# A change to a kernel

A Trainium2 kernel in raw Bass. Each change is traced through the code before it is run; then its result is given, and at the end why.

## The inputs

From the reference program:

~~~python
D_MODEL = 1024
BATCH = 1
SEQ = 1024
DEPTH = 1
CHUNK = 64
N_META = 16
N_SB_HEADS = 8
SB_HEAD_DIM = 64
SB_WIDTH = N_SB_HEADS * SB_HEAD_DIM
CONV_CHANNELS = 512
CONV_KERNEL = 31
MIX_WIDTH = SB_WIDTH + CONV_CHANNELS
IN_COLS = 3 * SB_WIDTH + 2 * CONV_CHANNELS
D_FF = ((8 * D_MODEL // 3 + 255) // 256) * 256
QUERY_BLOCK = 128
EPS = 1e-6
kernel_name = "hybrid_stickbreak_conformer_conv_block"
_drawn_inputs = setup_inputs
def setup_inputs(seed: int = 0) -> dict:
    key = jax.random.key(seed)
    ks = jax.random.split(key, 16)
    f32 = jnp.float32
    nrm = lambda k, shape, s: jax.random.normal(k, shape, f32) * s
    return {
        "x": jax.random.normal(ks[0], (BATCH, SEQ, D_MODEL), f32),
        "meta_tokens": nrm(ks[1], (N_META, D_MODEL), 1.0),
        "mix_norm_g": 1.0 + nrm(ks[2], (DEPTH, D_MODEL), 0.02),
        "w_in": nrm(ks[3], (DEPTH, D_MODEL, IN_COLS), D_MODEL ** -0.5),
        "conv_dw_w": nrm(ks[4], (DEPTH, CONV_KERNEL, CONV_CHANNELS), CONV_KERNEL ** -0.5),
        "conv_dw_b": nrm(ks[5], (DEPTH, CONV_CHANNELS), 0.02),
        "conv_ln_g": 1.0 + nrm(ks[6], (DEPTH, CONV_CHANNELS), 0.02),
        "conv_ln_b": nrm(ks[7], (DEPTH, CONV_CHANNELS), 0.02),
        "w_out": nrm(ks[8], (DEPTH, MIX_WIDTH, D_MODEL), MIX_WIDTH ** -0.5),
        "ffn_norm_g": 1.0 + nrm(ks[9], (DEPTH, D_MODEL), 0.02),
        "w_gate": nrm(ks[10], (DEPTH, D_MODEL, D_FF), D_MODEL ** -0.5),
        "w_up": nrm(ks[11], (DEPTH, D_MODEL, D_FF), D_MODEL ** -0.5),
        "w_down": nrm(ks[12], (DEPTH, D_FF, D_MODEL), D_FF ** -0.5),
        "final_norm_g": 1.0 + nrm(ks[13], (D_MODEL,), 0.02),
    }
def setup_inputs(seed=0):
    import zlib
    import numpy as np
    out = dict(_drawn_inputs(seed))
    spreads = {}
    factors = {'mix_norm_g': 4.137,
     'conv_dw_b': 3.813,
     'conv_ln_g': 15.863,
     'conv_ln_b': 36.056,
     'ffn_norm_g': 4.37,
     'final_norm_g': 20.543}
    for name, (base, spread) in spreads.items():
        noise = np.random.default_rng([zlib.crc32(name.encode()), seed]).standard_normal(out[name].shape)
        drawn = base * np.exp(spread * noise) if base else spread * noise
        out[name] = __import__('jax').numpy.asarray(drawn.astype(out[name].dtype))
    for name, factor in factors.items():
        out[name] = (out[name] * factor).astype(out[name].dtype)
    return out
~~~

## The kernel

This version passes the check below. Parts that the changes do not touch are left out, as marked.

~~~python
import math
from contextlib import ExitStack
import concourse.bass as bass
from concourse import mybir
F32 = mybir.dt.float32
F32R = mybir.dt.float32r
BF16 = mybir.dt.bfloat16
ALU = mybir.AluOpType
ACT = mybir.ActivationFunctionType
P = 128
BANK = 512
PASSES = ((0, 0), (0, 1), (1, 0))
def hybrid_block(nc, x, meta_tokens, mix_norm_g, w_in, conv_dw_w, conv_dw_b, conv_ln_g, conv_ln_b,
                 w_out, ffn_norm_g, w_gate, w_up, w_down, final_norm_g, out, v_dram):
    D = x.shape[2]
    L = x.shape[1]
    META = meta_tokens.shape[0]
    T = META + L
    KD = D // P
    KH = KD // 2
    TILES = L // P
    CONV_K, CH = conv_dw_w.shape[1], conv_dw_w.shape[2]
    FF = w_gate.shape[2]
    CHUNKS = FF // P // 2
# ... lines 25 to 33 stand in the diff
    assert PAIRS == CH // P == 4 and TILES == 8 and KD == 8
    w_in_t = w_in[0].rearrange("(k p) c -> p k c", p=P)
    w_out_t = w_out[0].rearrange("(k p) c -> p k c", p=P)
# ... lines 37 to 39 left out
    Q0, K0, V0, CA0, CG0 = 0, SB, 2 * SB, 3 * SB, 3 * SB + CH
    W3 = 2 * (-(-T // 6))
    ALL_TOKENS = [(g * W3, min(W3, T - g * W3)) for g in range(3)]
    OUT_TOKENS = [(META + g * BANK, BANK) for g in range(L // BANK)]
    UNITS = [(0, 1), (0, 2), (0, 0), (1, 0), (0, 7), (1, 1), (1, 7), (1, 2),
             (0, 6), (0, 3), (1, 6), (1, 3), (0, 5), (0, 4), (1, 5), (1, 4)]
    assert sorted(UNITS) == [(h, i) for h in range(2) for i in range(TILES)]
    def width(i):
        return META + P * (i + 1)
    def z_chunks(i):
        w = width(i)
        n = -(-w // BANK)
# ... lines 52 to 58 stand in the diff
        for _, i in UNITS:
            c.append(c[-1] + len(f(i)))
        return c
    CZ, CT = counted(z_chunks), counted(t_banks)
    NZ, NT, NU, NG = CZ[-1], CT[-1], len(UNITS), 2
    assert CZ[2] == 2 and NT % 4 == 0
    FIRST_HALF = max(n for n, (_, i) in enumerate(UNITS) if i < TILES // 2)
# ... lines 66 to 70 left out
    PROJ = [(kind, g, 0) for kind, g in GROUPS[:6]] + [t for p in range(PAIRS) for t in groups_of(p)]
# ... lines 72 to 75 left out
    NP = CONV_K + 3
    ctx = ExitStack()
    with ctx:
        def sem(name):
            return ctx.enter_context(nc.semaphore(name))
# ... lines 81 to 88 left out
        HL = L // 2
        (hn_hi, hn_lo, wo_lo, wo_hi, wo_raw, t_hi, t_lo, ost, gfb, osq) = region(
            "region1", 2 * KD * T,
            [("hn_hi", [P, KD, T], F32R), ("hn_lo", [P, KD, T], F32R)],
            [("wo_lo", [P, KD, D], F32R), ("wo_hi", [P, KD, D], F32R)],
# ... lines 94 to 107 stand in the diff
             ("wd_lo", [P, 2, D], F32R), ("act_hi", [P, 2, L], F32R)],
            [("skip_2", [P, 3 * KD * HL], F32), ("act_f", [P, 2, L], F32), ("skip_3", [P, 2 * D], F32),
             ("wd_f", [P, 2, D], F32)])
        (wv_hi, wv_lo, mix) = region(
            "region3", KD * L,
            [("wv_hi", [P, KD, SB], F32R), ("wv_lo", [P, KD, SB], F32R)],
            [("mix", [P, TILES, KD, P], F32)])
# ... lines 115 to 127 left out
        def keep(name, shape, dt):
            return ctx.enter_context(nc.sbuf_tensor(name, shape, dt))
        raw = keep("raw", [P, 2, KD * P], F32)
        ones = keep("ones", [P, 1], F32)
        zeros = keep("zeros", [P, 1], F32)
        ident = keep("ident", [P, P], F32)
        ident_bf = keep("ident_bf", [P, P], BF16)
        mask_bf = keep("mask_bf", [P, P], BF16)
# ... lines 136 to 141 stand in the diff
        bn6 = keep("bn6", [P, 6], F32)
        bn2 = keep("bn2", [P, 2 * TILES], F32)
        ln_var = keep("ln_var", [P, TILES], F32)
        ln_rstd = keep("ln_rstd", [P, TILES], F32)
        ps = ctx.enter_context(nc.psum_tensor("ps", [P, 8, BANK], F32))
        PJ, Z, TB, PV = 0, 2, 4, 6
        def slot_of(of_a, of_b, n):
            s_ = SLOT[n]
            return of_a[:, s_, :, :] if s_ < 4 else of_b[:, s_ - 4, :, :]
        def w_hi_of(n):
            return slot_of(wa_hi, wb_hi, n)
        def w_lo_of(n):
# ... lines 154 to 159 left out
        par_loaded, g1_loaded, g2_loaded, gf_loaded = sem("par_loaded"), sem("g1_loaded"), sem("g2_loaded"), sem("gf_loaded")
        x_loaded = [sem(f"x_loaded{t}") for t in range(TILES + 1)]
        g1_spread, g1_copied = sem("g1_spread"), sem("g1_copied")
        wv_loaded, wvhi_done, wvlo_done = [sem(f"wv_loaded{j}") for j in range(4)], sem("wvhi_done"), sem("wvlo_done")
        consts, par_t, par_ready = sem("consts"), sem("par_t"), sem("par_ready")
        x_sumsq, x_var, x_rstd, xn_ready = sem("x_sumsq"), sem("x_var"), sem("x_rstd"), sem("xn_ready")
        xt_ready, xhi_ready, xlo_ready = sem("xt_ready"), sem("xhi_ready"), sem("xlo_ready")
        raw_loaded = [sem("raw_loaded0"), sem("raw_loaded1")]
        whi_done, wlo_done = sem("whi_done"), sem("wlo_done")
        v_ready, v_copied = sem("v_ready"), sem("v_copied")
        v_stored = [sem("v_stored0"), sem("v_stored1")]
# ... lines 171 to 180 stand in the diff
        wo_hi_s, wo_lo_s = sem("wo_hi_s"), sem("wo_lo_s")
        wo_ready, h_ready = sem("wo_ready"), sem("h_ready")
        xres_loaded = [sem("xres_loaded0"), sem("xres_loaded1")]
        h_sumsq, h_var, h_rstd, hn_ready = sem("h_sumsq"), sem("h_var"), sem("h_rstd"), sem("hn_ready")
        ht_ready, hf_ready, hhi_ready, hlo_ready = sem("ht_ready"), sem("hf_ready"), sem("hhi_ready"), sem("hlo_ready")
        t_summed, thi_ready, tlo_ready = sem("t_summed"), sem("thi_ready"), sem("tlo_ready")
        fw_loaded, fu_loaded, s_summed, fhi_done, flo_done = sem("fw_loaded"), sem("fu_loaded"), sem("s_summed"), sem("fhi_done"), sem("flo_done")
        wd_loaded, dhi_done, dlo_done = sem("wd_loaded"), sem("dhi_done"), sem("dlo_done")
        p_ready, c_copied, c_added = sem("p_ready"), sem("c_copied"), sem("c_added")
        silu_done, prod_done = sem("silu_done"), sem("prod_done")
        act_hi_s, act_lo_s, d_ready, d_added = sem("act_hi_s"), sem("act_lo_s"), sem("d_ready"), sem("d_added")
        o_sumsq, o_var, o_rstd, o_ready = sem("o_sumsq"), sem("o_var"), sem("o_rstd"), sem("o_ready")
        o_half = sem("o_half")
        o_stored = [sem(f"o_stored{n}") for n in range(4)]
        def past(n):
            return n + 1
        WO_AT = 6
        AHEAD = BUFS - 1
# ... lines 199 to 207 left out
        Z_BANKS = [(Z, Z + 1, PJ + 1)[m % 3] if m < 6 else (PJ, Z, Z + 1, PJ + 1)[(m - 6) % 4] for m in range(NZ)]
# ... lines 209 to 275 left out
        def _(sp):
# ... lines 277 to 290 left out
            def load_wv(j):
                sp.dma_start(wv_raw[:, 2 * j:2 * j + 2, :],
                             w_in_t[:, 2 * j:2 * j + 2, V0:V0 + SB]).then_inc(wv_loaded[j], 16)
            sp.dma_start(g1row[:, :], mix_norm_g[0:1, :]).then_inc(g1_loaded, 16)
# ... lines 295 to 303 left out
            for n, v in enumerate((conv_dw_b, conv_ln_g, conv_ln_b)):
# ... lines 305 to 308 left out
                j = nth_weight(kind, p)
                load_tile(j, j % 2, w_in_t, {"cg": CG0, "ca": CA0, "k": K0, "q": Q0}[kind] + P * p)
            for kind, p in WEIGHTS[:4]:
# ... lines 312 to 318 stand in the diff
            def pair_loads(p):
                more = p + 1 < PAIRS
                if more:
                    for kind, q in WEIGHTS[4 + 4 * p:6 + 4 * p]:
                        load_weight(kind, q)
# ... lines 324 to 335 stand in the diff
                    for kind, q in WEIGHTS[6 + 4 * p:8 + 4 * p]:
                        load_weight(kind, q)
# ... lines 338 to 343 stand in the diff
            for n in range(4):
                ks = slice(2 * n, 2 * n + 2)
                sp.dma_start(wo_raw[:, ks, :], w_out_t[:, ks, :]).then_inc(wo_loaded[n], 16)
            sp.dma_start(g2b[:, :], ffn_norm_g[0].partition_broadcast(P)).then_inc(g2_loaded, 16)
            def load_block(b):
# ... lines 349 to 353 left out
                src = (w_gate_t, w_up_t)[b % 2]
                f = 2 * (b // 2)
                sp.dma_start(raw_f, src[:, :, P * f:P * (f + 2)]).then_inc(fw_loaded, 16)
            load_block(0)
            sp.wait_ge(conv_step, past((CONV_K + 1) * PAIRS))
# ... lines 359 to 382 left out
            for dh in range(2):
                sp.wait_ge(o_ready, TILES + dh)
                cols = slice(dh * BANK, (dh + 1) * BANK)
# ... lines 386 to 391 left out
        def _(pool):
# ... lines 393 to 400 left out
            pool.affine_select(out=ident[:, :], in_=ident[:, :], compare_op=ALU.not_equal, fill=1.0,
                               base=0, pattern=[[-1, P]], channel_multiplier=1).then_inc(consts, 1)
            pool.affine_select(out=ident_bf[:, :], in_=ident_bf[:, :], compare_op=ALU.not_equal, fill=1.0,
                               base=0, pattern=[[-1, P]], channel_multiplier=1).then_inc(consts, 1)
            pool.affine_select(out=mask_bf[:, :], in_=mask_bf[:, :], compare_op=ALU.is_ge, fill=0.0,
                               base=0, pattern=[[1, P]], channel_multiplier=-1).then_inc(consts, 1)
            def root(src, v, dst, scale, ready, n, v_sem, r_sem):
# ... lines 408 to 410 left out
                rows = src.shape[0]
# ... lines 412 to 415 left out
            def lo(j, slot, dst, hi):
                pool.wait_ge(whi_done, j + 1)
                pool.tensor_tensor(dst, raw[:, slot, :], hi.bitcast(F32), ALU.subtract).then_inc(wlo_done, 1)
# ... lines 419 to 431 left out
            for kind, p in WEIGHTS[2:4]:
                lo_weight(kind, p)
# ... lines 434 to 444 stand in the diff
                pool.wait_ge(ln_agg, i + 1)
                pool.tensor_scalar(ln_var[:, i:i + 1], bn2[:, 2 * i + 1:2 * i + 2], 1.0, EPS, ALU.mult, ALU.add).then_inc(ln_var_s, 1)
# ... lines 447 to 451 left out
            def weight_lo(b, k):
# ... lines 453 to 456 left out
                src = {1: quarter(0, 0), 2: quarter(0, 1), 4: quarter(1, 1)}.get(k, w_f_of(n))
                pool.tensor_tensor(w_lo_of(n), src, w_hi_of(n).bitcast(F32), ALU.subtract).then_inc(flo_done, 1)
            ln_root(0)
            def up_first_lo(k):
                n = NTH[1, k]
                pool.wait_ge(fhi_done, HI_NTH[1, k] + 1)
                pool.tensor_tensor(w_lo_of(n), w_f_of(n), w_hi_of(n).bitcast(F32), ALU.subtract).then_inc(flo_done, 1)
            def weight_sum(b, k):
                n, s_ = NTH[b, k], SUM_OF[k]
                dst = w_f_of(n)
# ... lines 467 to 550 left out
        def _(act):
# ... lines 552 to 615 left out
            def sigmoid_gate(p, which):
                if p >= 2:
                    act.wait_ge(conv_step, past((CONV_K + 1) * (p - 1)))
                for g in which:
                    c0, n = ALL_TOKENS[g]
# ... lines 621 to 631 left out
            def split_hi(kind, g, p):
                c0, n = tok(kind, g)
                act.wait_ge(pj_ready, pj_count(kind, g, p))
                if g == 0:
                    act.wait_ge(z_ready, past(NZ * p))
                for h in range(2):
                    dst = kd[0:DH, h, 0, c0:c0 + n] if kind == "k" else qst[0:DH, h, g * BANK:(g + 1) * BANK]
                    act.activation(dst, ps[DH * h:DH * h + DH, pj_bank(kind, g), 0:n], ACT.Copy).then_inc(pj_hi, 1)
            def mix_hi(i, part):
                if i and part == 0:
                    act.wait_ge(ms_used, i)
                if i and part == 1:
                    act.wait_ge(wo_ready, 2 * i)
# ... lines 645 to 670 stand in the diff
                        m = CT[n] + b
                        act.wait_ge(t_ready, past(NT * p + m + 1))
                        act.wait_ge(pv_used, past(NT * p + max(m - 3, 0)))
# ... lines 674 to 687 stand in the diff
                for n in range(HELD_BACK, AHEAD):
                    sigmoids(n)
                for n in range(NU):
# ... lines 691 to 693 left out
                    if n + AHEAD < NU:
                        sigmoids(n + AHEAD)
                    if n > 1:
# ... lines 697 to 707 stand in the diff
                        act.activation(wo_hi[:, k, :], wo_raw[:, k, :], ACT.Copy).then_inc(wo_hi_s, 1)
                if p + 2 < PAIRS:
                    sigmoid_gate(p + 2, range(2))
                elif more:
                    for g in range(2):
# ... lines 713 to 719 stand in the diff
                act.wait_ge(ln_back, i + 1)
                for c in range(4):
                    act.activation(mix[:, i, 4 + c, :], ps[:, Z + 1, c * P:(c + 1) * P], ACT.Silu,
                                   bias=par[:, c, CONV_K + 2:CONV_K + 3],
# ... lines 724 to 730 left out
            def evac_h(i):
                c = slice((i % 4) * P, (i % 4 + 1) * P)
                act.wait_ge(ht_ready, i + 1)
                act.activation(hn2f[:, i // 4, :, c],
                               ps[:, TB:TB + 2, :].rearrange("p b (k t) -> p (b k) t", k=4), ACT.Copy).then_inc(hf_ready, 1)
# ... lines 736 to 742 left out
            def weight_hi(b, k):
# ... lines 744 to 746 left out
                if k in (1, 2, 4):
                    act.wait_ge(fw_loaded, 16 * (b + 1))
                    src = {1: quarter(0, 0), 2: quarter(0, 1), 4: quarter(1, 1)}[k]
                else:
                    act.wait_ge(s_summed, summed(b, SUM_OF[k]))
                    src = w_f_of(n)
# ... lines 753 to 869 left out
        def _(dve):
# ... lines 871 to 915 left out
            def split_lo(kind, g, p):
                c0, n = tok(kind, g)
                order = SPLIT.index((kind, g, p))
                for h in range(2):
                    dve.wait_ge(pj_hi, 2 * order + h + 1)
                    src = ps[DH * h:DH * h + DH, pj_bank(kind, g), 0:n]
                    if kind == "k":
                        dst, high = kd[0:DH, h, 1, c0:c0 + n], kd[0:DH, h, 0, c0:c0 + n]
                    else:
                        dst, high = qst[DH:2 * DH, h, g * BANK:(g + 1) * BANK], qst[0:DH, h, g * BANK:(g + 1) * BANK]
                    last = dve.tensor_tensor(dst, src, high.bitcast(F32), ALU.subtract)
                last.then_inc(pj_free_dve, 1)
            def tap(p, j):
                base = (CONV_K + 1) * p
# ... lines 930 to 944 left out
                else:
# ... lines 946 to 948 left out
                    dve.tensor_tensor(mix[:, :, bass.ds(4 + p, 1), :].rearrange("p i a t -> p i (a t)"),
                                      acc[:, 0, :].rearrange("p (i t) -> p i t", i=TILES),
                                      acc[:, 1, :].rearrange("p (i t) -> p i t", i=TILES), ALU.add).then_inc(conv_step, 1)
# ... lines 952 to 957 left out
            taps = [list(range(CONV_K + 1)) for _ in range(PAIRS)]
            some_taps(0, taps[0], 24)
            def w_out_lo(k):
                dve.wait_ge(wo_hi_s, k + 1)
                dve.tensor_tensor(wo_lo[:, k, :], wo_raw[:, k, :], wo_hi[:, k, :].bitcast(F32),
                                  ALU.subtract).then_inc(wo_lo_s, 1)
            def mix_lo(i, part):
                dve.wait_ge(ms_hi_s, ms_count(i, part))
# ... lines 966 to 979 stand in the diff
                    assert not now
                    for (kind, g), n in zip(GROUPS[6:10], (2, 3, 2, 2)):
# ... lines 982 to 988 left out
                        some_taps(p, now, n)
                    step_values(p)
# ... lines 991 to 997 stand in the diff
                        split_lo("q", 1, p)
                    if more and (n < 2 or n > 8):
                        some_taps(p + 1, ahead, 1)
                    elif not more:
# ... lines 1002 to 1013 stand in the diff
                pair(p, p + 1 < PAIRS)
            def ln_stats(i):
                dve.wait_ge(ln_t, i + 1)
                dve.bn_stats(bn6[:, :], ps[:, Z, :]).then_inc(ln_stat, 1)
                dve.wait_ge(ln_stat, i + 1)
                dve.bn_aggr(bn2[:, 2 * i:2 * i + 2], bn6[:, :]).then_inc(ln_agg, 1)
            def ln_normalise(i):
                dve.wait_ge(ln_rstd_s, i + 1)
                dve.wait_ge(ln_agg, i + 1)
                dve.tensor_scalar(mix[:, i, 4:8, :].rearrange("p k t -> p (k t)"), ps[:, Z, :],
                                  bn2[:, 2 * i:2 * i + 1], ln_rstd[:, i:i + 1], ALU.subtract, ALU.mult).then_inc(ln_norm, 1)
            def residual(i):
                dve.wait_ge(xres_loaded[i % 2], 16 * (i // 2 + 1))
                hrow = mix[:, i, :, :].rearrange("p k t -> p (k t)")
                for dh in range(2):
                    dve.wait_ge(wo_ready, 2 * i + dh + 1)
                    c = slice(dh * BANK, (dh + 1) * BANK)
                    dve.tensor_tensor(hrow[:, c], ps[:, (PJ, PV)[i % 2] + dh, :], hrow[:, c], ALU.add).then_inc(h_ready, 1)
# ... lines 1032 to 1202 left out
        def _(pe):
# ... lines 1204 to 1220 left out
            def project_v(b, part=slice(None)):
# ... lines 1222 to 1231 left out
                for n, (k, s, m) in list(enumerate(order))[part]:
# ... lines 1233 to 1236 left out
                    last = pe.matmul(ps[:, PV + b % 2, :], hn[s][:, k, c0:c0 + P], wv[m][:, k, :],
# ... lines 1238 to 1240 left out
            def transpose_par():
                pe.wait_ge(par_loaded, 64)
                for c in range(4):
                    last = pe.transpose(ps[:, PJ, c * NP:(c + 1) * NP], par_nat[:, c * P:(c + 1) * P], ident[0:NP, 0:NP])
# ... lines 1245 to 1256 left out
            def groups(which):
                for kind, g, p in which:
                    n_ = PROJ.index((kind, g, p))
                    bank = pj_bank(kind, g)
                    if g == 0:
                        pe.wait_ge(wlo_done, nth_weight(kind, p) + 1)
                    if n_ == 0:
                        pe.wait_ge(par_ready, 1)
                        pe.wait_ge(xlo_ready, TILES + 1)
                    earlier = [t for t in PROJ[:n_] if pj_bank(*t[:2]) == bank]
                    if earlier:
                        pe.wait_ge(*freed(*earlier[-1]))
                    for q in range(1, PAIRS):
                        if (kind, g, p) in groups_of(q)[:2]:
                            pe.wait_ge(z_free, past(NZ * (q - 1) + max(m + 1 for m in range(NZ) if Z_BANKS[m] == bank)))
                    slot = nth_weight(kind, p) % 2
                    c0, n = tok(kind, g)
                    w_, hn = (wp_hi, wp_lo), (hn_hi, hn_lo)
                    for k in range(KD):
                        for s, m in PASSES:
                            last = pe.matmul(ps[:, bank, 0:n], w_[s][:, slot, k, :], hn[m][:, k, c0:c0 + n],
                                             start=(k == 0 and s == m == 0), stop=(k == KD - 1 and s == 1))
                    last.then_inc(pj_ready, 1)
# ... lines 1280 to 1288 stand in the diff
                        pe.wait_ge(k_dup[0], 16 * (p + 1))
                    if width(i) > 2 * W3 and all(width(j) <= 2 * W3 for _, j in UNITS[:n]):
                        pe.wait_ge(k_dup[1], 16 * (p + 1))
                    if n == 0 or i >= 4 and all(j < 4 for _, j in UNITS[:n]):
                        pe.wait_ge(*freed("q", i // 4, p))
                    d0 = META + i * P
                    for c, (c0, cols, used) in enumerate(z_chunks(i)):
                        m = CZ[n] + c
                        if z_before(m):
                            pe.wait_ge(z_free, past(NZ * p + z_before(m)))
                        if m in (2, 6):
                            pe.wait_ge(*freed(*(todo[-2] if m == 2 else todo[-1])))
                        for part in range(2):
                            last = pe.matmul(ps[:, Z_BANKS[m], 0:cols], qst[:, h, i * P:(i + 1) * P],
                                             kd[:, h, part, c0:c0 + cols], start=(part == 0),
                                             stop=(part == 1 and c0 + used <= d0))
                        lo, hi = max(d0, c0), c0 + used
                        if hi > lo:
                            last = pe.matmul(ps[:, Z_BANKS[m], lo - c0:hi - c0], ident_bf[:, :],
                                             mask_bf[:, lo - d0:hi - d0], start=False, stop=True)
                        last.then_inc(z_ready, 1)
                def transpose_w(n, banks):
                    h, i = UNITS[n]
                    for b in banks:
# ... lines 1313 to 1319 stand in the diff
                                                gq[:, n % BUFS, kb * P:(kb + 1) * P], ident[:, :])
                        last.then_inc(t_ready, 1)
                def attend(n):
                    h, i = UNITS[n]
                    if n == 0:
# ... lines 1325 to 1338 stand in the diff
                groups(todo[-1:])
                for n in range(HELD_BACK, AHEAD - 1):
                    scores(n)
                for n in range(NU + 1):
                    if 0 < n and n + AHEAD < NU:
                        scores(n + AHEAD)
# ... lines 1345 to 1361 stand in the diff
            def ln_forward(i):
                if i == 0:
                    pe.wait_ge(conv_step, past((CONV_K + 1) * PAIRS))
                else:
                    pe.wait_ge(ln_norm, i)
                for c in range(4):
                    last = pe.transpose(ps[:, Z, c * P:(c + 1) * P], mix[:, i, 4 + c, :], ident[:, :])
                last.then_inc(ln_t, 1)
            def ln_backward(i):
                pe.wait_ge(ln_norm, i + 1)
                pe.wait_ge(ln_silu, 4 * i)
                for c in range(4):
                    last = pe.transpose(ps[:, Z + 1, c * P:(c + 1) * P], mix[:, i, 4 + c, :], ident[:, :])
                last.then_inc(ln_back, 1)
            def w_out_part(i, part):
                if i == 0:
                    pe.wait_ge(wo_lo_s, 4 * (part + 1))
                pe.wait_ge(ms_lo_s, ms_count(i, part))
                ms, wo = (ms_hi, ms_lo), (wo_hi, wo_lo)
                for dh in range(2):
                    if i >= 2 and part == 0:
                        pe.wait_ge(h_ready, 2 * (i - 2) + dh + 1)
                    for k in range(4):
                        for s, m in PASSES:
                            last = pe.matmul(ps[:, (PJ, PV)[i % 2] + dh, :], ms[s][:, part, k, :],
                                             wo[m][:, 4 * part + k, dh * BANK:(dh + 1) * BANK],
                                             start=(part == 0 and k == 0 and s == m == 0),
                                             stop=(part == 1 and k == 3 and s == 1))
                    if part:
                        last.then_inc(wo_ready, 1)
                if not part:
                    last.then_inc(ms_used, 1)
            def transpose_h(i):
                pe.wait_ge(hn_ready, i + 1)
                pe.wait_ge(hf_ready, i)
                for k in range(KD):
                    last = pe.transpose(ps[:, TB + k // 4, (k % 4) * P:(k % 4 + 1) * P],
                                        xn2[:, k * P:(k + 1) * P], ident[:, :])
                last.then_inc(ht_ready, 1)
# ... lines 1401 to 1408 stand in the diff
                bank = {1: x_, 6: x_, 7: x_, 4: x_, 5: y_, 2: z_, 3: w_}[k]
                tokens = {1: (b0_hi[:, 0:KH, :], b0_lo[:, 0:KH, :]), 2: (b0_hi[:, KH:KD, :], b0_lo[:, KH:KD, :]),
                          3: (b1_hi[:, :, :], b1_lo[:, :, :])}
                for t, of in enumerate((5, 6, 7, 4)):
                    tokens[of] = (t_hi[:, t, :, :], t_lo[:, t, :, :])
# ... lines 1414 to 1431 left out
                for j in range(KH):
                    for s, m in PASSES:
                        last = pe.matmul(ps[:, bank, :], w[s][:, j, :], tokens[k][m][:, j, :],
                                         start=(k not in (6, 7, 4) and j == 0 and s == m == 0),
                                         stop=(j == KH - 1 and s == 1), skip_group_check=(k in (1, 6, 7, 4)))
                last.then_inc(p_ready, 1)
# ... lines 1438 to 1440 left out
            def down(c):
# ... lines 1442 to 1444 left out
                for n in range(2 * TILES):
# ... lines 1446 to 1450 left out
                    for t in range(2):
                        for s, m in PASSES:
                            last = pe.matmul(ps[:, TB + n % 4, :], a[s][:, t, i * P:(i + 1) * P],
                                             w_[m][:, t, dh * BANK:(dh + 1) * BANK],
# ... lines 1455 to 1460 stand in the diff
                    ln_forward(i + 1)
                    w_out_part(i + 1, 0)
                    ln_backward(i + 1)
                w_out_part(i, 1)
# ... lines 1465 to 1501 left out
def kernel(**inputs):
# ... lines 1503 to 1507 left out
    for name in _INS:
        a = np.ascontiguousarray(inputs[name])
        arrays[f"in_{name}"] = a
        args.append(nc.dram_tensor(f"in_{name}", a.shape, mybir.dt.from_np(a.dtype), kind="ExternalInput").ap())
    x = inputs["x"]
# ... lines 1513 to 1519 stand in the diff
~~~

## The check

Each version is built for the chip and then run in the instruction-level simulator with its race detector on. The run must end, and the outputs must be finite and agree with the reference within bounds. A version can fail by a data race, a semaphore race, a deadlock, NaN or inf, wrong values, a read of memory that it has not written, or a refusal by the build. The simulator fills memory that was never written with NaN and refuses most reads of bytes that still belong to an earlier tile.

## Change 1, to the kernel above

~~~diff
--- before.py
+++ after.py
@@ -25,9 +25,9 @@
     SB = w_out.shape[1] - CH
     DH = 64
     PAIRS = SB // (2 * DH)
-    KB = T // P + 1
+    KB = T // P
     PAD = CONV_K - 1 - META
-    FRONT = P - META
+    IN_CORNER = P - META
     SCALE = 1.0 / math.sqrt(DH)
     BUFS = 5
     EPS = 1e-6
@@ -52,7 +52,7 @@
         c = max(2 * (-(-w // (2 * n))), 256)
         return [(a, min(c, max(w - a, 256)), min(c, w - a)) for a in range(0, w, c)]
     def t_banks(i):
-        nb = i + 2
+        nb = i + 1
         return [range(a, min(a + 4, nb)) for a in range(0, nb, 4)]
     def counted(f):
         c = [0]
@@ -94,14 +94,16 @@
             [("wo_raw", [P, KD, D], F32)],
             [("t_hi", [P, 4, KH, HL], F32R), ("t_lo", [P, 4, KH, HL], F32R)],
             [("ost", [P, 3, D], F32), ("gfb", [P, D], F32), ("osq", [P, D], F32)])
-        (xin, xnorm, xsq, g1b, g1row, ones_1, v_stage, wv_raw, qst, kd, gq, w_t, vs, vs_back, v_last, vs_of, b0_hi, b0_lo, b1_hi, b1_lo, hn2f,
+        (xin, xnorm, xsq, g1b, g1row, ones_1, v_stage, wv_raw, qst, kd, gq, w_t, vs, vs_back, v_last, vs_of, v_edge, vc, vc_back, vc_of, g_corner, corner_w, b0_hi, b0_lo, b1_hi, b1_lo, hn2f,
          skip_1, act_lo, wd_hi, wd_lo, act_hi, skip_2, act_f, skip_3, wd_f) = region(
             "region2", 5 * KD * HL,
             [("xin", [P, TILES + 1, D], F32), ("xnorm", [P, 2, D], F32), ("xsq", [P, D], F32), ("g1b", [P, D], F32),
              ("g1row", [1, D], F32), ("ones_1", [1, P], F32), ("v_stage", [P, 2, SB], F32), ("wv_raw", [P, KD, SB], F32)],
-            [("qst", [P, 2, L], F32R), ("kd", [P, 2, 2, T], F32R), ("gq", [P, BUFS, KB * P], F32),
+            [("qst", [P, 2, L], F32R), ("kd", [P, 2, 2, T], F32R), ("gq", [P, BUFS, T], F32),
              ("w_t", [P, 4, 4, P], F32), ("vs", [P, KB, P], F32), ("vs_back", [P, KB, P], F32),
-             ("v_last", [P, PAIRS, TILES], F32), ("vs_of", [P, KB, 2, P], F32)],
+             ("v_last", [P, PAIRS, TILES], F32), ("vs_of", [P, KB, 2, P], F32), ("v_edge", [P, PAIRS, TILES], F32),
+             ("vc", [P, 2, SB], F32), ("vc_back", [P, 2, SB], F32), ("vc_of", [P, PAIRS, 2, P], F32),
+             ("g_corner", [P, 2, P], F32), ("corner_w", [P, 2, 4, META], F32)],
             [("b0_hi", [P, KD, HL], F32R), ("b0_lo", [P, KD, HL], F32R), ("b1_hi", [P, KH, HL], F32R),
              ("b1_lo", [P, KH, HL], F32R), ("hn2f", [P, 2, KD, HL], F32)],
             [("skip_1", [P, 3 * KD * HL], F32), ("act_lo", [P, 2, L], F32R), ("wd_hi", [P, 2, D], F32R),
@@ -136,6 +138,8 @@
         par = keep("par", [P, 4, NP], F32)
         half = keep("half", [P, 1], F32)
         sumsq = keep("sumsq", [P, 3 * (TILES + 1)], F32)
+        own = keep("own", [P, 2, 4, META], F32)
+        own_tile = keep("own_tile", [P, 4, META], F32)
         sumsq_1 = keep("sumsq_1", [P, 2], F32)
         var = keep("var", [P, 3 * (TILES + 1)], F32)
         rstd = keep("rstd", [P, 3 * (TILES + 1)], F32)
@@ -171,10 +175,12 @@
         pj_ready, pj_free_dve, pj_free_act = sem("pj_ready"), sem("pj_free_dve"), sem("pj_free_act")
         pj_hi = sem("pj_hi")
         k_dup, v_loaded, v_zeroed = [sem("k_dup0"), sem("k_dup1")], sem("v_loaded"), sem("v_zeroed")
+        vc_loaded, vc_stepped, own_done = sem("vc_loaded"), sem("vc_stepped"), sem("own_done")
+        corner_copied, corner_ready, corner_spread, corner_used = sem("corner_copied"), sem("corner_ready"), sem("corner_spread"), sem("corner_used")
         v_stepped, last_loaded = sem("v_stepped"), sem("last_loaded")
         u_zeroed, conv_step = sem("u_zeroed"), sem("conv_step")
         z_ready, z_free, scanned = sem("z_ready"), sem("z_free"), sem("scanned")
-        front_zeroed, t_ready, t_copied, pv_used, pv_evac = sem("front_zeroed"), sem("t_ready"), sem("t_copied"), sem("pv_used"), sem("pv_evac")
+        t_ready, t_copied, pv_used, pv_evac = sem("t_ready"), sem("t_copied"), sem("pv_used"), sem("pv_evac")
         ln_t, ln_stat, ln_agg, ln_var_s, ln_rstd_s, ln_norm = sem("ln_t"), sem("ln_stat"), sem("ln_agg"), sem("ln_var_s"), sem("ln_rstd_s"), sem("ln_norm")
         ln_back, ln_silu, ms_hi_s, ms_lo_s, ms_used = sem("ln_back"), sem("ln_silu"), sem("ms_hi_s"), sem("ms_lo_s"), sem("ms_used")
         wo_loaded = [sem(f"wo_loaded{n}") for n in range(4)]
@@ -312,7 +318,7 @@
                 load_weight(kind, p)
             sp.wait_ge(v_stored[0], 16 * 5)
             sp.wait_ge(v_stored[1], 16 * 4)
-            sp.wait_ge(v_zeroed, 2)
+            sp.wait_ge(v_zeroed, 1)
             def copy_keys(p, g, cols):
                 sp.wait_ge(*freed("k", g, p))
                 sp.dma_start(kd[DH:2 * DH, :, :, cols].bitcast(F32), kd[0:DH, :, :, cols].bitcast(F32)).then_inc(k_dup[g - 1], 16)
@@ -324,12 +330,13 @@
                 else:
                     copy_keys(p, 1, slice(0, 2 * W3))
                 sp.wait_ge(pv_used, past(NT * p))
-                sp.dma_start(vs[FRONT:P, 0, :], v_dram[0:META, bass.ds(P * p, P)]).then_inc(v_loaded, 16)
-                sp.dma_start(vs[:, 1:KB, :], v_dram[META:T, bass.ds(P * p, P)].rearrange(
+                sp.dma_start(vs[:, :, :], v_dram[0:KB * P, bass.ds(P * p, P)].rearrange(
                     "(b p) c -> p b c", p=P)).then_inc(v_loaded, 16)
-                sp.dma_start(vs_back[FRONT + 1:P, 0, :], v_dram[0:META - 1, bass.ds(P * p, P)]).then_inc(v_loaded, 16)
-                sp.dma_start(vs_back[:, 1:KB, :], v_dram[META - 1:T - 1, bass.ds(P * p, P)].rearrange(
+                sp.dma_start(vs_back[1:P, 0, :], v_dram[0:P - 1, bass.ds(P * p, P)]).then_inc(v_loaded, 16)
+                sp.dma_start(vs_back[:, 1:KB, :], v_dram[P - 1:KB * P - 1, bass.ds(P * p, P)].rearrange(
                     "(b p) c -> p b c", p=P)).then_inc(v_loaded, 16)
+                sp.dma_start(v_edge[:, p, :], v_dram[0:KB * P, bass.ds(P * p, P)].rearrange(
+                    "(i t) c -> t c i", t=P)[P - 1], allow_slow_non_contiguous=True).then_inc(last_loaded, 16)
                 sp.dma_start(v_last[:, p, :], v_dram[META:T, bass.ds(P * p, P)].rearrange(
                     "(i t) c -> t c i", t=P)[P - 1], allow_slow_non_contiguous=True).then_inc(last_loaded, 16)
                 if more:
@@ -338,6 +345,13 @@
                 if more:
                     copy_keys(p, 1, slice(0, 2 * W3))
                 copy_keys(p, 2, slice(2 * W3, T))
+                if p == 0:
+                    for h in range(2):
+                        for j in range(4):
+                            rows = slice(DH * h + META * j, DH * h + META * (j + 1))
+                            for dst, back in ((vc, 0), (vc_back, 1)):
+                                src = v_dram[P - back:P - back + KB * P, :].rearrange("(b j t) c -> j t b c", b=2, j=4)
+                                sp.dma_start(dst[rows, :, :], src[j, 0:META]).then_inc(vc_loaded, 16)
             for p in range(PAIRS):
                 pair_loads(p)
             sp.wait_ge(*used_up("q", PAIRS - 1))
@@ -434,11 +448,21 @@
             pool.wait_ge(xlo_ready, TILES + 1)
             pool.wait_ge(v_stored[0], 16 * 5)
             pool.wait_ge(v_stored[1], 16 * 4)
-            pool.memset(vs[:, 0, :], 0.0).then_inc(v_zeroed, 1)
-            pool.memset(vs_back[:, 0, :], 0.0).then_inc(v_zeroed, 1)
+            pool.memset(vs_back[0:1, 0, :], 0.0).then_inc(v_zeroed, 1)
+            pool.memset(vc_of[:, :, :, :], 0.0).then_inc(v_zeroed, 1)
             for h in range(2):
                 pool.memset(vs_of[:, :, h, DH * (1 - h):DH * (1 - h) + DH], 0.0).then_inc(v_zeroed, 1)
-            pool.memset(gq[:, :, 0:FRONT], 0.0).then_inc(front_zeroed, 1)
+            pool.memset(own[:, :, :, :], 1.0).then_inc(own_done, 1)
+            pool.wait_ge(own_done, 1)
+            pool.affine_select(out=own[:, :, :, :].rearrange("p h i c -> p (h i) c"), in_=own[:, :, :, :].rearrange("p h i c -> p (h i) c"),
+                               compare_op=ALU.is_ge, fill=0.0, base=0, pattern=[[-META, 8], [0, META]],
+                               channel_multiplier=1).then_inc(own_done, 1)
+            pool.wait_ge(own_done, 2)
+            pool.affine_select(out=own[:, :, :, :].rearrange("p h i c -> p (h i) c"), in_=own[:, :, :, :].rearrange("p h i c -> p (h i) c"),
+                               compare_op=ALU.is_ge, fill=0.0, base=META - 1, pattern=[[META, 8], [0, META]],
+                               channel_multiplier=-1).then_inc(own_done, 1)
+            pool.wait_ge(own_done, 3)
+            pool.tensor_tensor(own_tile[:, :, :], own[:, 0, :, :], own[:, 1, :, :], ALU.add).then_inc(own_done, 1)
             for kind, p in WEIGHTS[4:]:
                 lo_weight(kind, p)
             def ln_root(i):
@@ -645,26 +669,42 @@
                 if part:
                     act.wait_ge(ln_silu, 4 * (i + 1))
                 act.activation(ms_hi[:, part, :, :], mix[:, i, 4 * part:4 * part + 4, :], ACT.Copy).then_inc(ms_hi_s, 1)
+            def evac_attention(p, g):
+                act.wait_ge(corner_used, 2 * p + g + 1)
+                if g == 0:
+                    act.wait_ge(last_loaded, 32 * (p + 1))
+                for i in range(4 * g, 4 * g + 4):
+                    for cols, last_key in ((slice(0, IN_CORNER), v_edge), (slice(IN_CORNER, P), v_last)):
+                        last = act.activation(mix[:, i, p, cols], ps[:, PV + g, (i % 4) * P + cols.start:(i % 4) * P + cols.stop],
+                                              ACT.Identity, bias=last_key[:, p, i:i + 1])
+                last.then_inc(pv_evac, 1)
             def pair(p, more):
                 if more:
                     sigmoid_gate(p + 1, range(2 if p else 0, 3))
+                    for g in range(2 if p else 0):
+                        evac_attention(p - 1, g)
                     hi_weight("k", p, used_up("cg", p + 1))
                     hi_weight("q", p, used_up("ca", p + 1))
                     for g in range(2):
                         split_hi("k", g, p)
                 split_hi("q", 0, p)
+                if not more:
+                    for g in range(2):
+                        evac_attention(p - 1, g)
                 split_hi("k", 2, p)
                 if more:
                     hi_weight(*WEIGHTS[6 + 4 * p], used_up("k", p))
                 def sigmoids(n):
                     h, i = UNITS[n]
                     act.wait_ge(t_ready, past(NT * p + (CT[n - AHEAD] if n >= BUFS else 0)))
+                    if p or n >= BUFS:
+                        act.wait_ge(corner_copied, NU * p + max(n - AHEAD, 0))
                     chunks = z_chunks(i)
                     for c, (c0, _, used) in enumerate(chunks):
                         m = CZ[n] + c
                         act.wait_ge(z_ready, past(NZ * p + m + 1))
                         zp = ps[:, Z_BANKS[m], 0:used]
-                        act.activation(gq[:, n % BUFS, FRONT + c0:FRONT + c0 + used], zp, ACT.Sigmoid,
+                        act.activation(gq[:, n % BUFS, c0:c0 + used], zp, ACT.Sigmoid,
                                        scale=-SCALE).then_inc(z_free, 1)
                 def copy_t(n):
                     for b, blocks in enumerate(t_banks(UNITS[n][1])):
@@ -674,14 +714,12 @@
                         c = len(blocks) * P
                         act.activation(w_t[:, m % 4, 0:len(blocks), :].rearrange("p b t -> p (b t)"),
                                        ps[:, TB + m % 2, 0:c], ACT.Copy).then_inc(t_copied, 1)
-                def evac_attention(g, n):
-                    act.wait_ge(pv_used, past(NT * p + CT[n + 1]))
-                    if g == 0:
-                        act.wait_ge(last_loaded, 16 * (p + 1))
-                    for i in range(4 * g, 4 * g + 4):
-                        last = act.activation(mix[:, i, p, :], ps[:, PV + g, (i % 4) * P:(i % 4 + 1) * P], ACT.Identity,
-                                              bias=v_last[:, p, i:i + 1])
-                    last.then_inc(pv_evac, 1)
+                    h, i = UNITS[n]
+                    if n == 0 and p:
+                        act.wait_ge(corner_ready, 2 * p)
+                    at = DH * h + META * (i % 4)
+                    act.activation(g_corner[:, i // 4, at:at + META], gq[:, n % BUFS, P * (i + 1):P * (i + 1) + META],
+                                   ACT.Copy).then_inc(corner_copied, 1)
                 for n in range(HELD_BACK):
                     sigmoids(n)
                 split_hi("q", 1, p)
@@ -697,11 +735,10 @@
                         copy_t(n)
                     if n == 2 and more:
                         hi_weight(*WEIGHTS[7 + 4 * p], used_up("q", p))
-                    if n == FIRST_HALF + 2:
-                        evac_attention(0, FIRST_HALF)
-                        if not more:
-                            act.wait_ge(pv_evac, past(NG * PAIRS - 1))
-                            mix_hi(0, 0)
+                    if n == NU - 1 and not more:
+                        evac_attention(p, 0)
+                        act.wait_ge(pv_evac, past(NG * PAIRS - 1))
+                        mix_hi(0, 0)
                     if not more and WO_AT <= n < WO_AT + KD:
                         k = n - WO_AT
                         act.wait_ge(wo_loaded[k // 2], 16)
@@ -713,7 +750,7 @@
                         split_hi("k", g, p + 1)
                 else:
                     mix_hi(1, 0)
-                evac_attention(1, NU - 1)
+                    evac_attention(p, 1)
             for p in range(PAIRS):
                 pair(p, p + 1 < PAIRS)
             def ln_silu_of(i):
@@ -966,14 +1003,31 @@
                 dve.tensor_tensor(ms_lo[:, part, :, :], mix[:, i, 4 * part:4 * part + 4, :],
                                   ms_hi[:, part, :, :].bitcast(F32), ALU.subtract).then_inc(ms_lo_s, 1)
             def step_values(p):
-                dve.wait_ge(v_loaded, 64 * (p + 1))
+                dve.wait_ge(v_loaded, 48 * (p + 1))
                 for h in range(2):
                     dh = slice(DH * h, DH * h + DH)
                     dve.tensor_tensor(vs_of[:, :, h, dh], vs_back[:, :, dh], vs[:, :, dh], ALU.subtract).then_inc(v_stepped, 1)
+            def spread(p, b):
+                if p == b == 0:
+                    dve.wait_ge(own_done, 4)
+                    dve.wait_ge(vc_loaded, 16 * 16)
+                    dve.wait_ge(v_zeroed, 4)
+                    for h in range(2):
+                        rows = slice(DH * h, DH * h + DH)
+                        for q in range(2):
+                            of = [t[rows, q, :].rearrange("r (p c) -> r p c", p=PAIRS)[:, :, rows] for t in (vc_back, vc)]
+                            dve.tensor_tensor(vc_of[rows, :, q, rows], of[0], of[1], ALU.subtract).then_inc(vc_stepped, 1)
+                if p:
+                    dve.wait_ge(corner_used, 2 * (p - 1) + b + 1)
+                dve.wait_ge(corner_ready, 2 * p + b + 1)
+                corner = ps[:, Z + 1, P * b + IN_CORNER:P * (b + 1)].unsqueeze(1).to_broadcast([P, 4, META])
+                dve.tensor_tensor(corner_w[:, b, :, :], corner, own_tile[:, :, :], ALU.mult).then_inc(corner_spread, 1)
             def pair(p, more):
                 now, ahead = taps[p], taps[p + 1] if more else None
                 if more:
                     some_taps(p, now, len(now) - 8)
+                    if p:
+                        spread(p - 1, 1)
                     for g, n in zip(range(3), (3, 3, 2)):
                         glu(g, p + 1)
                         some_taps(p, now, n)
@@ -991,7 +1045,7 @@
                 for n, (h, i) in enumerate(UNITS):
                     w = width(i)
                     dve.wait_ge(z_free, past(NZ * p + CZ[n + 1]))
-                    gates = gq[:, n % BUFS, FRONT:FRONT + w][:, ::-1]
+                    gates = gq[:, n % BUFS, 0:w][:, ::-1]
                     dve.tensor_tensor_scan(out=gates, data0=gates, data1=ones_row(w),
                                            initial=1.0, op0=ALU.mult, op1=ALU.mult).then_inc(scanned, 1)
                     if n == HELD_BACK - 1:
@@ -1002,12 +1056,15 @@
                         some_taps(p, now, 1)
                     if not more and n >= WO_AT + 6:
                         w_out_lo(n - WO_AT - 6)
-                    if not more and n == NU - 2:
-                        mix_lo(0, 0)
                 assert more or not now
+                spread(p, 0)
                 if p + 2 == PAIRS:
                     for g in range(2):
                         split_lo("k", g, p + 1)
+                    spread(p, 1)
+                if not more:
+                    mix_lo(0, 0)
+                    spread(p, 1)
             def ones_row(w):
                 return ones[:, 0:1].broadcast_to([P, w])
             for p in range(PAIRS):
@@ -1280,9 +1337,23 @@
             groups(PROJ[:6])
             for b in range(TILES - 2, TILES + 1):
                 project_v(b)
+            def transpose_corner(p, b):
+                pe.wait_ge(z_free, past(NZ * (p + 1)))
+                pe.wait_ge(corner_copied, NU * p + (NU if b else FIRST_HALF + 1))
+                pe.transpose(ps[:, Z + 1, P * b:P * (b + 1)], g_corner[:, b, :], ident[:, :]).then_inc(corner_ready, 1)
+            def attend_corner(p, b):
+                if p == b == 0:
+                    pe.wait_ge(vc_stepped, 4)
+                pe.wait_ge(corner_spread, 2 * p + b + 1)
+                out_of = ps[:, PV + b, :].rearrange("p (i t) -> p i t", i=4)[:, :, IN_CORNER:P]
+                pe.matmul(out_of, vc_of[:, p, b, :], corner_w[:, b, :, :], start=False, stop=True,
+                          skip_group_check=True).then_inc(corner_used, 1)
             def pair(p, behind):
                 todo = groups_of(p)
-                groups(todo[2:-1])
+                groups(todo[2:3])
+                for b in range(2 if p else 0):
+                    attend_corner(p - 1, b)
+                groups(todo[3:-1])
                 def scores(n):
                     h, i = UNITS[n]
                     if n == 0:
@@ -1313,7 +1384,6 @@
                         m = CT[n] + b
                         if b == 0:
                             pe.wait_ge(scanned, NU * p + n + 1)
-                            pe.wait_ge(front_zeroed, 1)
                         pe.wait_ge(t_copied, past(NT * p + max(m - 1, 0)))
                         for j, kb in enumerate(t_banks(i)[b]):
                             last = pe.transpose(ps[:, TB + m % 2, j * P:(j + 1) * P],
@@ -1325,14 +1395,14 @@
                         pe.wait_ge(pv_evac, past(NG * p))
                         pe.wait_ge(v_stepped, 2 * (p + 1))
                         pe.wait_ge(v_zeroed, 4)
-                    ends = [n_ for n_, u in enumerate(UNITS) if u[1] // 4 == i // 4]
+                    first = min(n_ for n_, u in enumerate(UNITS) if u[1] // 4 == i // 4)
                     for b, blocks in enumerate(t_banks(i)):
                         m = CT[n] + b
                         pe.wait_ge(t_copied, past(NT * p + m + 1))
                         for j, kb in enumerate(blocks):
                             last = pe.matmul(ps[:, PV + i // 4, (i % 4) * P:(i % 4 + 1) * P],
-                                             vs_of[:, kb, h, :], w_t[:, m % 4, j, :], start=(kb == 0 and n == ends[0]),
-                                             stop=(kb == i + 1 and n == ends[-1]), skip_group_check=True)
+                                             vs_of[:, kb, h, :], w_t[:, m % 4, j, :], start=(kb == 0 and n == first),
+                                             stop=False, skip_group_check=True)
                         last.then_inc(pv_used, 1)
                 for n in range(HELD_BACK):
                     scores(n)
@@ -1345,17 +1415,20 @@
                     if n < NU:
                         nb = len(t_banks(UNITS[n][1]))
                         if n != 1:
-                            transpose_w(n, range(min(2, nb)))
+                            transpose_w(n, range(nb))
                     if n == 0:
                         scores(AHEAD - 1)
                         transpose_w(1, range(len(t_banks(UNITS[1][1]))))
                         scores(AHEAD)
                     if n in behind:
                         behind[n]()
+                    if n == NU - 3:
+                        transpose_corner(p, 0)
                     if n:
                         attend(n - 1)
-                    if n < NU and n != 1:
-                        transpose_w(n, range(2, nb))
+                    if n == NU - 2 and p == PAIRS - 1:
+                        attend_corner(p, 0)
+                transpose_corner(p, 1)
             groups(groups_of(0)[:2])
             for p in range(PAIRS - 1):
                 pair(p, {NU - 1: lambda: groups(groups_of(p + 1)[:1]), NU: lambda: groups(groups_of(p + 1)[1:2])})
@@ -1401,8 +1474,6 @@
             def first_tile():
                 pe.wait_ge(z_free, past(NZ * PAIRS))
                 ln_forward(0)
-                w_out_part(0, 0)
-                ln_backward(0)
             def product(b, k):
                 n = NTH[b, k]
                 x_, y_, z_, w_ = banks(b)
@@ -1455,6 +1526,9 @@
                                              start=(t == 0 and s == m == 0), stop=(t == 1 and s == 1))
                     last.then_inc(d_ready, 1)
             pair(PAIRS - 1, {NU: first_tile})
+            w_out_part(0, 0)
+            attend_corner(PAIRS - 1, 1)
+            ln_backward(0)
             pe.wait_ge(pv_evac, past(NG * PAIRS))
             for i in range(TILES):
                 if i + 1 < TILES:
@@ -1513,7 +1587,7 @@
     out = nc.dram_tensor("out", x.shape, F32, kind="ExternalOutput").ap()
     tokens = x.shape[1] + inputs["meta_tokens"].shape[0]
     width = inputs["w_out"].shape[1] - inputs["conv_dw_w"].shape[2]
-    v_dram = nc.dram_tensor("v_dram", (tokens, width), F32).ap()
+    v_dram = nc.dram_tensor("v_dram", (tokens + P, width), F32).ap()
     hybrid_block(nc, *args, out, v_dram)
     r = run_bass_kernel_spmd(nc, [arrays], core_ids=[0])
     return r.results[0]["out"]
~~~

### Trace

1. Hunks in order.
 - KB goes from T//P+1 = 9 to 8. FRONT becomes IN_CORNER = 112. `t_banks` uses nb = i+1.
 - region2's second layout shrinks `gq`, `vs`, `vs_back` and `vs_of`, and adds `v_edge`, `vc`, `vc_back`, `vc_of`, `g_corner` and `corner_w`.
 - New kept tensors are `own` and `own_tile`.
 - New semaphores are vc_loaded, vc_stepped, own_done and corner_copied/ready/spread/used. front_zeroed is removed.
 - SP: new `vs`/`vs_back`/`v_edge`/`vc` loads, and v_zeroed wait 1.
 - Pool: new memsets and the `own` mask.
 - ACT: `evac_attention` moved, with two biases; the corner copy is added in `copy_t`.
 - DVE: `spread`, and `mix_lo(0, 0)` moved.
 - PE: `transpose_corner` and `attend_corner`; `w_out_part(0, 0)` moved out of `first_tile`.
 - v_dram gains P rows.

2. Algebra. The tile's keys number 16+128(i+1). Blocks 0..i cover 128(i+1) of them, leaving 16 corner keys. Query t stands at 16+128i+t. For t < 112 every corner key lies past the query, its gate is 1, and the sum telescopes to row 128i+127. That row is `v_edge`, used for `slice(0, IN_CORNER)`. For t >= 112 the corner product plus `v_last` is used. The two pieces agree.

3. DRAM bounds. `vc` reads v_dram[128:1152], but `src[j, 0:META]` touches at most row 128+512+384+15 = 1039, which is written. `vc_back` ends at row 1038. The padding rows are only spanned by the view. `vs_back[0:1, 0]` is zeroed by Pool and the load fills rows 1..127. No unwritten row is read.

4. Load counts. `v_loaded` gets three DMAs per pair, matching 48*(p+1). `last_loaded` gets two, matching 32*(p+1). `vc_loaded` gets 2*4*2 = 16 DMAs, matching 16*16. The Pool increments of v_zeroed are 2 + 2 = 4, and SP needs the first only for row 0 of `vs_back`. The counts hold.

5. Mask. The two selects keep p-16q >= 0 and 15+16q-p >= 0, so q = p//16. Adding halves gives i = (p//16)%4. `g_corner` places a unit at 64h+16(i%4), the same row order as `vc`. own_done steps 1, 2, 3, 4 are waited in turn.

6. Space in region2, declared as `5 * KD * HL` = 5*8*512 = 20480 words per partition (81920 bytes). Second layout, in words:
 - qst 2*1024 = 2048; kd 2*2*1040 = 4160, total 6208
 - gq 5*1040 = 5200, total 11408
 - w_t 4*4*128 = 2048, total 13456
 - vs 1024 and vs_back 1024, total 15504
 - v_last 32, total 15536
 - vs_of 8*2*128 = 2048, total 17584
 - v_edge 32, total 17616
 - vc 2*512 = 1024, total 18640; vc_back 1024, total 19664
 - vc_of 4*2*128 = 1024, total 20688
 - g_corner 256, total 20944
 - corner_w 2*4*16 = 128, total 21072.

 That is 84288 bytes, 2368 bytes more than declared.

7. Is the declared size really a limit, and is the sum read correctly? The old layout gives 2048+4160+5760+2048+1152+1152+32+2304 = 18656, which fits. The third layout gives 4096+4096+2048+2048+8192 = 20480 exactly. The fourth gives 12288+4*2048 = 20480 exactly. Region1 (16640) and region3 (8192) are likewise filled exactly by their largest layouts, and the `skip_1` fillers show that members are laid end to end. So `vc_of` crosses the end, and `g_corner` and `corner_w` lie wholly beyond it. The body of `region` is left out. With an explicit size argument, a size check or a view past the base tensor stops the build. If neither exists, the three tensors fall on whatever follows region2.

8. PSUM accumulation. `start` is set only on each bank's first unit (n = 0 for bank PV, n = 4 for PV+1). Every later column is overwritten and its bit set, and the corner matmul with start=False then adds on set bits. `corner_used` precedes evacuation. This part is sound.

9. Deadlock for the last pair. PE at n = 14 waits for spread(3,0), which DVE runs after scan 15. Scan 15 needs z_free of unit 15, whose scores PE issued at n = 11. `w_out_lo` needs wo_hi_s from ACT iterations 6 to 9. ACT's `evac_attention(p, 0)` at n = 15 needs corner_used 7, which comes from that PE step. The chain is acyclic. Where `copy_t(0)` and `copy_t(1)` are called is left out, so sigmoids(5)'s wait on corner_copied 1 cannot be traced fully.

10. Bank Z+1. `spread(p, 0)` reads columns 112..127 while `transpose_corner(p, 1)` writes columns 128..255 of the same bank, on all quadrants. The transpose waits for z_free and for corner_copied NU*(p+1), which ACT raises after t_ready of unit 15; that follows scan 15, not the spread. For p < 3, PE's `attend_corner(p, 0)`, the first waiter on corner_spread, comes after the transpose. No printed line orders the two. The Trainium skill's page "PSUM — Partial Sum Buffer" says that two engines in one bank and quadrant collide even at different columns. For p = 3 the attend at n = 14 does order them. This is a second fault, possible for p = 0..2.

11. Reuse of Z+1 by the next pair's scores: `attend_corner(p-1, 1)` is issued before `scores`, and its corner_spread wait covers the DVE read. `g_corner` reuse is held by `corner_ready, 2 * p`.

12. Ranking. The overflow of region2 is arithmetic and is met while the kernel is being constructed. The unordered use of bank Z+1 comes only at run time. The forecast is a refusal by the build for lack of room in region2, with a bank race as the next candidate if `region` does not check its size.

Verdict before the run: the build refuses it (chance of passing: 7 in 100).

### Result

The version failed with a data race.

~~~text
PsumBankConflict: PSUM bank conflict (core 0): PE WRITE(ps) and the earlier DVE READ(ps) both use PSUM bank 3, partitions 0-31, and nothing orders them: the earlier instruction is DVE instruction #114 and engine PE is only synchronized with DVE instructions through #108.
Prior Instruction I-3418 : DVE TensorTensor wait:S[corner_ready]>=1 out=[dt.float32@corner_w_set:[[128, 128], [1, 64]]] in=[dt.float32@ps_set+1648:[[4096, 128], [0, 4], [1, 16]], dt.float32@own_tile_set:[[64, 128], [1, 64]]] op=AluOpType.mult  update:S[corner_spread]++1
Current Instruction I-6184 :  PE Matmult wait:S[corner_copied]>=16 out=[dt.float32@ps_set+1664:[[4096, 128], [1, 128]]] in=[dt.float32@ident_set:[[128, 128], [1, 128]], dt.float32@g_corner_set+128:[[256, 128], [1, 128]]] start_tensor_calc=True stop_tensor_calc=True is_transpose=True tile_size=(128, 128) tile_position=(0, 0)  update:S[corner_ready]++1
~~~

## Trying a fix

Step 10: `transpose_corner(p, 1)` (I-6184, DVE synchronized only through #108) meets the #114 read of `spread(p, 0)` (I-3418) in bank 3. It needs `corner_spread` at 2p+1. Separately, deferred `evac_attention` may leave the next pair's `last_loaded` increments unordered; here SP first awaits the earlier ones.

~~~diff
--- before.py
+++ after.py
@@ -336,4 +336,6 @@
                 sp.dma_start(vs_back[:, 1:KB, :], v_dram[P - 1:KB * P - 1, bass.ds(P * p, P)].rearrange(
                     "(b p) c -> p b c", p=P)).then_inc(v_loaded, 16)
+                if p:
+                    sp.wait_ge(last_loaded, 32 * p)
                 sp.dma_start(v_edge[:, p, :], v_dram[0:KB * P, bass.ds(P * p, P)].rearrange(
                     "(i t) c -> t c i", t=P)[P - 1], allow_slow_non_contiguous=True).then_inc(last_loaded, 16)
@@ -1341,4 +1343,6 @@
                 pe.wait_ge(z_free, past(NZ * (p + 1)))
                 pe.wait_ge(corner_copied, NU * p + (NU if b else FIRST_HALF + 1))
+                if b:
+                    pe.wait_ge(corner_spread, 2 * p + 1)
                 pe.transpose(ps[:, Z + 1, P * b:P * (b + 1)], g_corner[:, b, :], ident[:, :]).then_inc(corner_ready, 1)
             def attend_corner(p, b):
~~~

Each `spread` adds one to `corner_spread`, so 2p+1 proves the first corner was read before PE rewrites the bank. `spread(p, 0)` needs only the scans, the first transpose and an older `corner_used`, so no cycle forms. SP waits only for its own earlier DMAs. Room in region2 evidently did not stop the build. The remaining risk is a later race over banks or semaphores whose lines are left out. Chance of passing: 77 in 100.

The patched version read memory that it had not written, or went out of bounds.

~~~text
RuntimeError: Attempt to read data for sbuf tensor vc_of (id: 36) accessed memory that's potentially conflicting with
  - mix (line 86, 
~~~

### A second try, on top of the first

The PSUM conflict is gone and a fault it hid shows, the one steps 6 and 7 foresaw. The message, cut after "line 86, ", says a read of `vc_of` conflicts with `mix`. Region2 holds 5*8*512 = 20480 words, but `vc_of` runs from 19664 to 20688 and `g_corner` and `corner_w` reach 21072; the likely neighbour is region3 with `mix`. The lines adding those tensors set it off. A repair must save 592 words. Half of `vc` and `vc_back` is never used: the rows of half h are read only at the 64 columns of head h in each pair. Storing just those makes each 512 words and the total 20048. The loads must then pick these columns, one DMA per q to keep patterns at three dimensions, giving 32 DMAs. Widening region2 would lean on unseen free room.

~~~diff
--- before.py
+++ after.py
@@ -103,5 +103,5 @@
              ("w_t", [P, 4, 4, P], F32), ("vs", [P, KB, P], F32), ("vs_back", [P, KB, P], F32),
              ("v_last", [P, PAIRS, TILES], F32), ("vs_of", [P, KB, 2, P], F32), ("v_edge", [P, PAIRS, TILES], F32),
-             ("vc", [P, 2, SB], F32), ("vc_back", [P, 2, SB], F32), ("vc_of", [P, PAIRS, 2, P], F32),
+             ("vc", [P, 2, PAIRS * DH], F32), ("vc_back", [P, 2, PAIRS * DH], F32), ("vc_of", [P, PAIRS, 2, P], F32),
              ("g_corner", [P, 2, P], F32), ("corner_w", [P, 2, 4, META], F32)],
             [("b0_hi", [P, KD, HL], F32R), ("b0_lo", [P, KD, HL], F32R), ("b1_hi", [P, KH, HL], F32R),
@@ -353,6 +353,9 @@
                             rows = slice(DH * h + META * j, DH * h + META * (j + 1))
                             for dst, back in ((vc, 0), (vc_back, 1)):
-                                src = v_dram[P - back:P - back + KB * P, :].rearrange("(b j t) c -> j t b c", b=2, j=4)
-                                sp.dma_start(dst[rows, :, :], src[j, 0:META]).then_inc(vc_loaded, 16)
+                                for q in range(2):
+                                    r0 = P - back + P * (4 * q + j)
+                                    src = v_dram[r0:r0 + META, :].rearrange("t (p c) -> t p c", p=PAIRS)
+                                    sp.dma_start(dst[rows, q, :].rearrange("t (p c) -> t p c", p=PAIRS),
+                                                 src[:, :, DH * h:DH * h + DH]).then_inc(vc_loaded, 16)
             for p in range(PAIRS):
                 pair_loads(p)
@@ -1013,10 +1016,10 @@
                 if p == b == 0:
                     dve.wait_ge(own_done, 4)
-                    dve.wait_ge(vc_loaded, 16 * 16)
+                    dve.wait_ge(vc_loaded, 16 * 32)
                     dve.wait_ge(v_zeroed, 4)
                     for h in range(2):
                         rows = slice(DH * h, DH * h + DH)
                         for q in range(2):
-                            of = [t[rows, q, :].rearrange("r (p c) -> r p c", p=PAIRS)[:, :, rows] for t in (vc_back, vc)]
+                            of = [t[rows, q, :].rearrange("r (p c) -> r p c", p=PAIRS) for t in (vc_back, vc)]
                             dve.tensor_tensor(vc_of[rows, :, q, rows], of[0], of[1], ALU.subtract).then_inc(vc_stepped, 1)
                 if p:
~~~

With 20048 of 20480 words used, `vc_of`, `g_corner` and `corner_w` all end inside region2. The row starts 128 - back + 512q + 128j equal the old ones, and the wait of 512 matches 32 DMAs. `vc_of` now overlies the end of `wv_raw`, but its memset waits for every stored value, as that of `vs_of` does. Later users of the bytes follow PE's corner matmuls. Unseen lines and values never yet compared remain the risk. Chance of passing: 77 in 100.

The patched version passed the check.

The check confirms both cures: bank order and room in region2. No chip ran the patched version. "`spread(p, 0)` needs only the scans" is false: its first call also waits for `own_done`, `vc_loaded` and `v_zeroed`, and taps, `step_values` and, for the last pair, `w_out_lo` precede it. The `last_loaded` hunk is unproven; its fault rests partly on waits inside the left-out `load_weight`.

## Why change 1 failed

The first rule is in the Trainium skill's "PSUM — Partial Sum Buffer": guard by bank and quadrant, not by address. Before the change nothing transposed a corner into bank `Z + 1`, so neither the DVE read in `spread` nor the PE write that meets it existed. A chip is exposed too (not run): if the two overlap in time, that page gives `PSUM_COLLISION` and wrong read data.

The second rule is about room: the members of one layout must together fit the words declared for the region, and the build cannot be relied on to check it: it did not refuse a layout that was too long. The old second layout came to 18656 words and stayed inside. The last members of an overlong one can fall on bytes that another tensor owns. The placing of the regions is in left-out lines, but the second run reported such a conflict.

The trace in hindsight. Step 10 found the race, lines and pairs included, and step 12 then ranked it second behind steps 6 and 7. The sum of step 6 was right, and the second run met its consequence. What was assumed is that the size given to `region` is enforced: step 7 said the body is left out, and its last sentence named the other outcome, tensors on whatever follows region2. Step 12 nevertheless forecast a refusal. The build did not refuse, and the excess surfaced in simulation as a conflict with `mix`, hidden at first by the race.

Step 10 could rest on printed lines, though `freed`, on which `groups` waits, is not printed.

In the patched version both faults are mended, and the design of the change stays.

To carry over. When two engines use the same PSUM bank and quadrant, even at different columns, look for a wait that orders one access before the other. Rank such a printed gap above a refusal that depends on an unprinted helper, but mend an overrun of declared space as well: it may surface as a conflict with a neighbour once the first fault is gone.
